# A change to a kernel

A Trainium2 kernel in raw Bass. Each change is traced through the code before it is run; then its result is given, and at the end why.

## The inputs

From the reference program:

~~~python
D_MODEL = 1024
BATCH = 1
SEQ = 512
DEPTH = 1
DEC_BATCH = 8
DEC_SEQ = 4
PAST_LEN = 2048
PAGE_SIZE = 128
HEAD_DIM = 64
HEADS_PER_GROUP = 8
DIL_GROUPS = ((128, 1), (512, 4), (2048, 16))
N_DIL = len(DIL_GROUPS)
N_ATTN_HEADS = N_DIL * HEADS_PER_GROUP
ATTN_WIDTH = N_ATTN_HEADS * HEAD_DIM
ATTN_OUT = HEADS_PER_GROUP * HEAD_DIM
ROT_DIM = HEAD_DIM // 4
ROPE_THETA = 500000.0
QUERY_BLOCK = 128
CONV_WIDTH = D_MODEL
CONV_K = 3
N_EXPERT_GROUPS = 4
EXPERTS_PER_GROUP = 4
TOP_K_IN_GROUP = 2
D_EXPERT = 512
RMS_EPS = 1e-6
IN_COLS = 3 * CONV_WIDTH + 3 * ATTN_WIDTH + 2 * D_MODEL
kernel_name = 'hybrid_conv_dilattn_hmoe_step'
~~~

The reference program's inputs, by name, type and shape:

~~~text
x_prompt: float32 [1, 512, 1024]
x_sample: float32 [8, 4, 1024]
cache_k1: float32 [1, 8, 128, 8, 64]
cache_v1: float32 [1, 8, 128, 8, 64]
cache_k2: float32 [1, 8, 512, 8, 64]
cache_v2: float32 [1, 8, 512, 8, 64]
cache_k3: float32 [1, 8, 2048, 8, 64]
cache_v3: float32 [1, 8, 2048, 8, 64]
state_conv: float32 [1, 8, 2, 1024]
c_prompt: float32 [1, 1024]
c_sample: float32 [8, 1024]
norm1_g: float32 [1, 1024]
norm2_g: float32 [1, 1024]
normf_g: float32 [1024]
w_ada: float32 [1, 1024, 6144]
b_ada: float32 [1, 6144]
w_in: float32 [1, 1024, 9728]
conv_w: float32 [1, 3, 1024]
w_conv_out: float32 [1, 1024, 1024]
w_attn_out: float32 [1, 512, 1024]
w_o: float32 [1, 1024, 1024]
w_rg: float32 [1, 1024, 4]
b_rg: float32 [1, 4]
w_re: float32 [1, 1024, 16]
b_re: float32 [1, 16]
w1: float32 [1, 4, 4, 1024, 512]
w3: float32 [1, 4, 4, 1024, 512]
w2: float32 [1, 4, 4, 512, 1024]
~~~

## The kernel

This version passes the check below. Parts that the changes do not touch are left out, as marked.

~~~python
from contextlib import ExitStack
import concourse.bass as bass
from concourse import mybir
F32 = mybir.dt.float32
F32R = mybir.dt.float32r
BF16 = mybir.dt.bfloat16
U16 = mybir.dt.uint16
I32 = mybir.dt.int32
ALU = mybir.AluOpType
ACT = mybir.ActivationFunctionType
AX = mybir.AxisListType
P = 128
D = 1024
KC = D // P
SEQ = 512
DEC_B, DEC_T = 8, 4
NS = DEC_B * DEC_T
NT = SEQ + NS
HALF = NT // 2
TILES = SEQ // P
HD = 64
HEADS = 8
GROUPS = 3
AC = HEADS * HD // P
WINDOWS = (128, 512, 2048)
SCALE = HD ** -0.5
EPS = 1e-6
NEG = -3.0e38
NE, DE = 16, 512
# ... lines 30 to 41 left out
C_P = 4 * KC
D_P = KC
A0, C0 = B_P, B_P + A_P
D0 = C0 + C_P
N_P = D0 + D_P
RING = 4
# ... lines 48 to 57 stand in the diff
UNITS = TILES
# ... lines 59 to 68 stand in the diff
    prompt_kv = ((k1_p, v1_p), (k2_p, v2_p), (k3_p, v3_p))
# ... lines 70 to 74 left out
    class Region:
        def __init__(self, at):
            self.at = at
        def __call__(self, name, shape, dt=F32):
            n = 2 if dt in (BF16, U16) else 4
            for s in shape[1:]:
                n *= s
            t = nc.alloc_sbuf_tensor_at(name, shape, dt, offset=self.at)
            self.at += -(-n // 32) * 32
            assert self.at <= top, (name, self.at, top)
            return t
    keep = Region(base)
    ident = keep("ident", [P, P])
    small = keep("small", [P, 96])
# ... lines 89 to 95 stand in the diff
    last2 = keep("last2", [P, KC, 2 + 2 * DEC_B])
    stat = keep("stat", [P, 8])
    rstd = keep("rstd", [P, 8])
# ... lines 99 to 101 left out
    adar = Region(yb_at)("adar", [P, RING, 2, BLOCK])
    yb = keep("yb", [P, KC, NT])
    hHi = keep("hHi", [P, KC, NT], F32R)
    hraw = Region(keep.at)("hraw", [P, KC, NT])
    hLo = keep("hLo", [P, KC, NT], F32R)
    wraw = keep("wraw", [P, RING, KC, P])
    whi = keep("whi", [P, RING, KC, P], F32R)
    wlo = keep("wlo", [P, RING, KC, P], F32R)
    c_region = keep.at
    QB = keep("QB", [P, GROUPS, AC, DEC_B, NS])
# ... lines 112 to 139 left out
    nb = r("nb", [P, 2])
# ... lines 141 to 175 left out
    ybHi = Region(toks_at)("ybHi", [P, KC, NT], F32R)
    ybLo = Region(yb_at)("ybLo", [P, KC, NT], F32R)
# ... lines 178 to 189 stand in the diff
    h2_at = r.at
    mixHi = r("mixHi", [P, KC, NT], F32R)
    bcp = r("bcp", [P, KC, P])
    bcs = r("bcs", [P, KC, NS])
    op = r("op", [P, 2, NT])
# ... lines 195 to 232 stand in the diff
    xgT = r("xgT", [P, 2, KC, TS])
# ... lines 234 to 240 left out
    r = Region(h2_at)
    e2Hi = r("e2Hi", [P, FC, D], F32R)
# ... lines 243 to 251 stand in the diff
    yb2 = r("yb2", [P, TILES + 1, D])
    junk3 = r("junk3", [P, D])
    psum = nc.alloc_psum_tensor("psum", [P, 8, 512], F32)
# ... lines 255 to 265 left out
    w1_v = w1[0].rearrange("g e (k p) f -> (g e) p k f", p=P)
    w3_v = w3[0].rearrange("g e (k p) f -> (g e) p k f", p=P)
    w2_v = w2[0].rearrange("g e (k p) f -> (g e) p k f", p=P)
    xp_v = x_prompt[0].rearrange("(n b a) d -> a b n d", b=4, a=TILES)
    yp_v = y_prompt[0].rearrange("(n b a) d -> a b n d", b=4, a=TILES)
    xall_v = x_prompt[0].rearrange("(n b a) d -> b n a d", b=4, a=TILES)
    xs_v = x_sample.rearrange("b q d -> (b q) d")
    ys_v = y_sample.rearrange("b q d -> (b q) d")
    def ada_source(nb, j):
        return wada[:, 2 * j:2 * j + 2, BLOCK * nb:BLOCK * nb + BLOCK]
# ... lines 276 to 294 left out
    SHIFTS = []
# ... lines 296 to 306 left out
        src = caches[0][kv][0, :, DEC_T:].rearrange("b r h d -> b (r h d)")
# ... lines 308 to 348 left out
        c, r_ = divmod(G - SLOTS_B, SLOTS_B)
# ... lines 350 to 353 left out
    with ExitStack() as ctx:
        def sem(name):
            return ctx.enter_context(nc.semaphore(name))
# ... lines 357 to 359 left out
        ada_in = [sem(f"ada_in{k}") for k in range(4)]
# ... lines 361 to 367 left out
        ada_pe = sem("ada_pe")
        ada_ev = sem("ada_ev")
        mrow_done = sem("mrow_done")
        mT_pe = sem("mT_pe")
        sq_done = sem("sq_done")
        ms_done = sem("ms_done")
        sqrt_done = sem("sqrt_done")
# ... lines 375 to 383 left out
        grp = sem("grp")
        bank_free = [sem("bank_free0"), sem("bank_free1")]
# ... lines 386 to 434 left out
        g_lo = sem("g_lo")
        xr_in = sem("xr_in")
        late_in = sem("late_in")
        op_done = sem("op_done")
        opT_pe = sem("opT_pe")
        x2_half = sem("x2_half")
        x2_done = sem("x2_done")
        op_half = sem("op_half")
# ... lines 443 to 455 stand in the diff
        pos_pe = sem("pos_pe")
# ... lines 457 to 462 left out
        e1_in = [sem("e1_in0"), sem("e1_in1")]
        e3_in = [sem("e3_in0"), sem("e3_in1")]
        e2_in = [sem("e2_in0"), sem("e2_in1")]
# ... lines 466 to 505 left out
        def _(sp):
# ... lines 507 to 542 left out
            for m in range(RING, C0):
# ... lines 544 to 546 left out
                if m == RING:
                    sp.wait_ge(ada_pe, len(ADA_FIRST))
# ... lines 549 to 556 stand in the diff
                if m < SHIFTS_AB + RING:
                    dst, src = SHIFTS[m - RING]
                    sp.dma_start(dst, src).then_inc(shift_out, 16)
# ... lines 560 to 583 left out
            with sp.Fori(0, KC - 1) as f:
                for j in range(RING):
                    shift_v3(bass.ds(f, 1), j)
                    sp.wait_ge(lo_done, 4 * f + (C0 + j + 1))
                    src, dst = branch_source(j, bass.ds(f * P + P, P))
                    sp.dma_start(dst, src).then_inc(raw_in[j], 16)
            for m in range(D0, N_P):
# ... lines 591 to 629 stand in the diff
            sp.dma_start(xg[:, 0, :], x_rows[2 * TS:3 * TS, :]).then_inc(xg_in[0], 16)
            with sp.Fori(1, pairs) as jp:
                for q in range(2):
                    e = sp.value_load(tab[0:1, bass.ds(2 * jp + q, 1)], min_val=0, max_val=NE - 1)
                    sp.wait_ge(a_pe, 2 * jp + (q - 1))
                    sp.dma_start(e1[:, q], w1_v[bass.ds(e, 1)].rearrange("e p k f -> (e p) k f")).then_inc(e1_in[q], 16)
# ... lines 636 to 656 left out
        def _(pe):
# ... lines 658 to 666 left out
            def modulation(bank, ring):
                for kk in range(2):
                    for j in range(RING):
                        mm = pe.matmul(psum[NS * j:NS * j + NS, bank, :], cT[:, 2 * j + kk, :], ring[:, j, kk, :],
                                       start=(kk == 0), stop=(kk == 1))
                mm.then_inc(ada_pe, 1)
# ... lines 673 to 698 left out
            for i in range(1, 4):
# ... lines 700 to 712 stand in the diff
                mm.then_inc(grp, 1)
# ... lines 714 to 889 left out
            def mixed_T(f):
                pe.wait_ge(op_done, f + 1)
                if f >= 1:
                    pe.wait_ge(x2_half, f)
                    pe.wait_ge(x2_done, f)
# ... lines 895 to 908 stand in the diff
                    src, rows_n = (bcp, P) if f % 2 else (bcs, NS)
                    for k in range(KC):
# ... lines 911 to 956 stand in the diff
                for s in range(tt + 1):
                    kk = P if s < TILES else NS
                    pe.matmul(psum[0:n, 5, 16 * tt:16 * tt + 16], (ones_b if s < tt else tri_b)[0:kk, 0:n],
                              chosen[0:kk, s, :], start=(s == 0), stop=(s == tt))
            for s in range(TILES + 1):
                kk = P if s < TILES else NS
# ... lines 963 to 976 stand in the diff
            pe.sem_inc(ye_pe, 4)
            pe.sem_inc(xgT_pe, 1)
            def rows_T(slot):
                for k in range(KC):
# ... lines 981 to 987 stand in the diff
                for q in range(2):
# ... lines 989 to 1015 left out
        def _(act):
# ... lines 1017 to 1145 left out
            with act.Fori(0, KC) as f:
                for j in range(RING):
                    split_hi(None, (j + LEAD) % RING, 16 * f + 16 * ((C0 + j + LEAD) // RING + 1), 8 * f + 2 * (C0 + j))
                    for t in range(2):
                        act.wait_ge(grp, 8 * f + (2 * (C0 + j) + t + 1))
# ... lines 1151 to 1153 left out
                            act.wait_ge(g_m1, 2 * f + (t + 3))
# ... lines 1155 to 1180 stand in the diff
            act.activation(rs1[:, 0], rs1[:, 11], ACT.Exp).then_inc(rt_act, 1)
# ... lines 1182 to 1225 left out
        def _(dve):
            local = [0]
            def own(ins):
                local[0] += 1
                ins.then_inc(dve_local, 1)
                dve.wait_ge(dve_local, local[0])
# ... lines 1232 to 1495 left out
            with dve.Fori(0, KC) as f:
                for j in range(RING):
                    split_lo((j + LEAD) % RING, 4 * f + (C0 + j + LEAD + 1))
                    for t in range(2):
# ... lines 1500 to 1502 left out
                        if j == 3:
# ... lines 1504 to 1512 left out
                            dve.tensor_scalar(hi, gmx[:, t, :], 1.0, None, ALU.mult).then_inc(g_hi, 1)
                            dve.wait_ge(g_hi, 2 * f + (t + 1))
                            dve.tensor_tensor(mixLo[:, bass.ds(f, 1), cols].rearrange("p k n -> p (k n)"),
                                              gmx[:, t, :], hi.bitcast(F32), ALU.subtract).then_inc(g_lo, 1)
            own(dve.tensor_scalar(A2[:, :, :], modT[:, 4 * KC:5 * KC, :], 1.0, None, ALU.add))
            own(dve.tensor_tensor(A2[:, :, :], A2[:, :, :], small[:, 56:64].unsqueeze(2).to_broadcast([P, KC, 9]),
# ... lines 1519 to 1525 stand in the diff
                cols = slice(P * f, P * f + P)
                dve.tensor_tensor(x2[:, 0:TILES, cols], psum[:, 2 + f % 2, :].rearrange("p (a n) -> p a n", n=P),
# ... lines 1528 to 1533 stand in the diff
                f = m - D0
# ... lines 1535 to 1537 left out
                for t in range(2):
                    dve.wait_ge(grp, 2 * m + t + 1)
# ... lines 1540 to 1542 left out
                    if t == 1:
                        ins.then_inc(op_half, 1)
                        ins = dve.tensor_tensor(op[:, f % 2, SEQ:NT].rearrange("p (b q) -> p b q", q=DEC_T),
# ... lines 1546 to 1557 stand in the diff
                        dve.tensor_copy(bcp[:, :, :], prm[:, :, 0:1].to_broadcast([P, KC, P])).then_inc(bc_done, 1)
                    else:
# ... lines 1560 to 1606 stand in the diff
            first_best(lg[:, :, 0:4], 0, 3, 2, 3, 4)
# ... lines 1608 to 1618 left out
            for r_ in range(2):
                own(dve.tensor_tensor(onehot[:, r_].rearrange("p t (g e) -> p t g e", g=4),
# ... lines 1621 to 1633 stand in the diff
            own(dve.scalar_tensor_tensor(onehot[:, 3], before, float(TS), ends[:, 5].unsqueeze(1).to_broadcast([P, 5, NE]),
                                         ALU.is_ge, ALU.mult))
            own(dve.tensor_tensor(onehot[:, 3], onehot[:, 3], cst[:, 80:80 + NE].unsqueeze(1).to_broadcast([P, 5, NE]),
# ... lines 1637 to 1646 stand in the diff
            own(dve.tensor_reduce(eidf[:, 0:TABLE], cmpt[:, :, :], AX.X, ALU.add))
# ... lines 1648 to 1653 left out
            own(dve.tensor_reduce(eidf[:, 47:48], eidf[:, 32:32 + more], AX.X, ALU.add))
# ... lines 1655 to 1666 stand in the diff
            dve.wait_ge(rt_act, 2)
# ... lines 1668 to 1674 left out
            def rows_T_copy(slot):
                dve.tensor_copy(xgT[:, slot, 0:4, :].rearrange("p k n -> p (k n)"), psum[:, 0, 0:4 * TS])\
                   .then_inc(xgT_ev, 1)
                dve.tensor_copy(xgT[:, slot, 4:8, :].rearrange("p k n -> p (k n)"), psum[:, 1, 0:4 * TS])\
# ... lines 1679 to 1690 stand in the diff
                        cols = slice(512 * n, 512 * n + 512)
                        dve.wait_ge(hi_done, 4 * jp + (N_P + 2 * q + n + 1))
# ... lines 1693 to 1704 left out
                    dve.tensor_tensor(hidLo[:, q].rearrange("p f n -> p (f n)"), h_q, hi.bitcast(F32),
                                      ALU.subtract).then_inc(g_lo, 1)
                    dve.wait_ge(xgT_pe, 2 * jp + (q + 3))
                    rows_T_copy(1 - q)
# ... lines 1709 to 1715 stand in the diff
                if tt <= TILES:
# ... lines 1717 to 1722 left out
                if tt:
                    dve.wait_ge(f_sq, a + 1)
                    dve.tensor_scalar(stat[0:m, a:a + 1], stat[0:m, a:a + 1], 1.0 / D, EPS, ALU.mult, ALU.add)\
                       .then_inc(ms_done, 1)
# ... lines 1727 to 1733 stand in the diff
        @block.gpsimd
        def _(pool):
            pool.memset(zrow[:, :], 0.0).then_inc(zrow_done, 1)
            pool.wait_ge(ada_pe, len(ADA_FIRST))
# ... lines 1738 to 1793 left out
            for g in range(GROUPS):
                for kv, src in enumerate((kn_rows, vn_rows)):
                    dst = sample_kv[g][kv][0, :, WINDOWS[g] - DEC_T:].rearrange("b q h d -> b (q h d)")
                    pool.dma_start(dst, src[g].rearrange("(b q) n -> b (q n)", q=DEC_T)).then_inc(tail_out, 16)
            pool.wait_ge(lt_ev, 2)
            pool.dma_start(conv_p[0, 0], ltok[0:2, :]).then_inc(conv_out, 16)
            pool.dma_start(conv_s[0].rearrange("b r c -> (b r) c"), ltok[2:18, :]).then_inc(conv_out, 16)
# ... lines 1801 to 1810 stand in the diff
            pairs = pool.value_load(tab[0:1, TABLE:TABLE + 1], min_val=NE // 2, max_val=MAX_PAIRS)
# ... lines 1812 to 1814 left out
            for tt in range(TILES + 1):
                n = P if tt < TILES else NS
                for r_, dst in enumerate((ya, yb2)):
# ... lines 1818 to 1824 stand in the diff
                pool.tensor_tensor(x2[0:n, tt, :], x2[0:n, tt, :], tokt[0:n, 0, :], ALU.mult).then_inc(f_y, 1)
# ... lines 1826 to 1833 left out
def _constants():
# ... lines 1835 to 1868 left out
        own = (new // DEC_T)[None, :] == 4 * half + j[:, None]
# ... lines 1870 to 1876 left out
    small[:, 32:32 + TABLE] = np.arange(TABLE) - NE
# ... lines 1878 to 1889 stand in the diff
    import numpy as _np
# ... lines 1891 to 1904 left out
~~~

## The check

Each version is built for the chip and then run in the instruction-level simulator with its race detector on. The run must end, and the outputs must be finite and agree with the reference within bounds. A version can fail by a data race, a semaphore race, a deadlock, NaN or inf, wrong values, a read of memory that it has not written, or a refusal by the build. The simulator fills memory that was never written with NaN and refuses most reads of bytes that still belong to an earlier tile.

## Change 1, to the kernel above

~~~diff
--- before.py
+++ after.py
@@ -48,10 +48,8 @@
 LEAD = 3
 BLOCK = 512
 ADA_FIRST = (0, 2, 1, 3)
-ADA_MID = (4, 5, 6, 7, 8, 9)
-ADA_LAST = (10, 11)
-ADA_LEAD = 2
-ADA_AT = {5 * i + 3: nb for i, nb in enumerate(ADA_MID)}
+ADA_MID = (4, 5, 6, 7, 8, 9, 10, 11)
+ADA_AT = {4 * i + 3: nb for i, nb in enumerate(ADA_MID)}
 SLOTS_B = 2 * 9
 UNIT_SLOTS = 4
 DEC_G0 = 2 * 46
@@ -59,10 +57,12 @@
 KEYS_P = SEQ + 2 * P
 KEYS_S = 2 * SEQ + P + GROUPS * NS
 ROT = 8
+XA_AT = {3: (0,), 4: (1,), 5: (2, 3), 6: (4, 5), 7: (6,)}
+XA_BANK = (7, 5, 6, 0, 1, 7, 5, 6)
 def _build(nc, x_prompt, x_sample, cache_k1, cache_v1, cache_k2, cache_v2, cache_k3, cache_v3,
            state_conv, c_prompt, c_sample, norm1_g, norm2_g, normf_g, w_ada, b_ada, w_in, conv_w,
            w_conv_out, w_attn_out, w_o, w_rg, b_rg, w_re, b_re, w1, w3, w2,
-           k_ident, k_tri, k_sel, k_small, k_ropec, k_ropes, k_maskp, k_masks,
+           k_ident, k_tri, k_small, k_ropec, k_ropes, k_maskp, k_masks,
            y_prompt, y_sample, k1_p, v1_p, k2_p, v2_p, k3_p, v3_p, conv_p,
            k1_s, v1_s, k2_s, v2_s, k3_s, v3_s, conv_s):
     caches = ((cache_k1, cache_v1), (cache_k2, cache_v2), (cache_k3, cache_v3))
@@ -89,7 +89,7 @@
     fold = keep("fold", [P, 32])
     cT = keep("cT", [P, KC, 32])
     stT = keep("stT", [P, KC, 2 * DEC_B])
-    modT = keep("modT", [P, 5 * KC, 9])
+    modT = keep("modT", [P, 6 * KC, 9])
     mrow = keep("mrow", [P, BLOCK])
     A1 = keep("A1", [P, KC, 9])
     A2 = keep("A2", [P, KC, 9])
@@ -178,12 +178,13 @@
     r = Region(c_region)
     mixLo = r("mixLo", [P, KC, NT], F32R)
     x2_at = r.at
+    oHi = r("oHi", [P, AC, NT], F32R)
+    oLo = r("oLo", [P, AC, NT], F32R)
+    assert r.at >= x2_at + TILES * D * 4
     gyc = r("gyc", [P, 2, HALF])
     gsg = r("gsg", [P, 2, HALF])
     gm1 = r("gm1", [P, 2, HALF])
     gmx = r("gmx", [P, 2, HALF])
-    oHi = r("oHi", [P, AC, NT], F32R)
-    oLo = r("oLo", [P, AC, NT], F32R)
     r = Region(x2_at)
     x2 = r("x2", [P, TILES + 1, D])
     tokt = r("tokt", [P, 3, D])
@@ -195,38 +196,40 @@
     assert r.at <= toks_at
     r = Region(toks_at)
     toks = r("toks", [NS, 3, D])
-    wr = r("wr", [P, KC, 20])
+    wr = r("wr", [P, KC, 32])
     tri = r("tri", [P, P])
     tri_b = r("tri_b", [P, P], BF16)
     ones_b = r("ones_b", [P, P], BF16)
     br = r("br", [P, 20])
     cst = r("cst", [P, 96])
-    sel = r("sel", [P, P + NS])
     sqp = r("sqp", [P, TILES + 1, KC])
-    sqj_at = r.at
     sqj = r("sqj", [P, TILES + 1, P], BF16)
-    lgT = Region(sqj_at)("lgT", [20, 2, P])
+    slotf = r("slotf", [P, 2, 5])
+    sloti = r("sloti", [P, 2, 5], I32)
+    cw = r("cw", [P, 2, 5])
+    shx = r("shx", [P, P + NS])
+    brb = r("brb", [P, 2, 20])
     r = Region(h2_at)
     h2 = r("h2", [P, TILES + 1, D])
     lg_at = r.at
     lg = r("lg", [P, 5, 20])
-    rt = r("rt", [P, 24, 5, 4])
+    rt = r("rt", [P, 14, 5, 4])
     rs1 = r("rs1", [P, 12, 5])
     onehot = r("onehot", [P, 4, 5, NE])
     chosen = r("chosen", [P, 5, NE], BF16)
     cmp6 = r("cmp6", [P, NE, COUNT_STEPS])
     ends = r("ends", [P, 7, NE])
+    upto = Region(r.at)("upto", [P, NE, NE])
     cmpt = r("cmpt", [1, TABLE, NE])
     eidf = r("eidf", [1, TABLE + 16])
     tab = r("tab", [1, TABLE + 4], I32)
-    slotf = r("slotf", [P, 2, 5])
-    sloti = r("sloti", [P, 2, 5], I32)
-    cw = r("cw", [P, 2, 5])
     assert r.at <= toks_at
     r = Region(oT_at)
-    e1 = r("e1", [P, 2, KC, DE])
-    e3 = r("e3", [P, 2, KC, DE])
+    e13 = r("e13", [P, 2, 2, KC, DE])
+    e1, e3 = e13[:, :, 0], e13[:, :, 1]
     e2_at = r.at
+    xa = Region(e2_at - (TILES + 1) * D * 4)("xa", [P, TILES + 1, D])
+    lgr = Region(e2_at - NT * 4)("lgr", [P, NT])
     e2 = r("e2", [P, 2, FC, D])
     h2T_at = r.at
     xg = r("xg", [TS, 2, D])
@@ -243,9 +246,7 @@
     hidHi = r("hidHi", [P, FC, TS], F32R)
     assert r.at <= lg_at
     r = Region(h2T_at)
-    h2T = r("h2T", [P, 2, KC, P])
-    gate2 = r("gate2", [P, D])
-    adar2 = r("adar2", [P, RING, 2, BLOCK])
+    xaT = r("xaT", [P, KC, NT])
     assert r.at <= x2_at
     r = Region(oT_at)
     ya = r("ya", [P, TILES + 1, D])
@@ -443,13 +444,18 @@
         bc_done = sem("bc_done")
         bcT_pe = sem("bcT_pe")
         bcT_ev = sem("bcT_ev")
+        wr_pad = sem("wr_pad")
         ss2_done = sem("ss2_done")
         h2_done = sem("h2_done")
-        h2T_pe = sem("h2T_pe")
-        h2T_ev = sem("h2T_ev")
+        xa_done = sem("xa_done")
+        xaT_pe = sem("xaT_pe")
+        xaT_act = sem("xaT_act")
+        xaT_dve = sem("xaT_dve")
+        shw_pe = sem("shw_pe")
+        shw_ev = sem("shw_ev")
+        lr_pe = sem("lr_pe")
+        lr_ev = sem("lr_ev")
         lg_pe = sem("lg_pe")
-        lgT_ev = sem("lgT_ev")
-        lgT_pe = sem("lgT_pe")
         rt_dve = sem("rt_dve")
         rt_act = sem("rt_act")
         oh_done = sem("oh_done")
@@ -549,8 +555,9 @@
                     for j in range(RING):
                         sp.dma_start(adar[:, j], ada_source(ADA_MID[0], j)).then_inc(ada_in[0], 16)
                 for j in range(RING):
-                    if ADA_AT.get(m - ADA_LEAD - j, ADA_MID[0]) != ADA_MID[0]:
-                        nb = ADA_AT[m - ADA_LEAD - j]
+                    lead = 3 + (j + 1) // 2
+                    if ADA_AT.get(m - lead, ADA_MID[0]) != ADA_MID[0]:
+                        nb = ADA_AT[m - lead]
                         if j == 0:
                             sp.wait_ge(ada_pe, nb)
                         sp.dma_start(adar[:, j], ada_source(nb, j)).then_inc(ada_in[0], 16)
@@ -591,39 +598,35 @@
                 sp.wait_ge(lo_done, m - RING + 1)
                 sp.dma_start(wraw[:, m % RING], piece_source(m)).then_inc(raw_in[m % RING], 16)
                 if m == D0 + RING - 1:
+                    sp.wait_ge(grp, 2 * (D0 - 1))
+                    for a in (0, 2):
+                        for b in range(4):
+                            sp.dma_start(x2[32 * b:32 * b + 32, a:a + 2, :], xall_v[b][:, a:a + 2, :]).then_inc(xr_in, 16)
+                if m == N_P - 2:
                     sp.wait_ge(grp, 2 * D0)
                     sp.wait_ge(g_lo, 2 * KC)
-                    for a in range(TILES):
-                        for b in range(4):
-                            sp.dma_start(x2[32 * b:32 * b + 32, a, :], xp_v[a, b]).then_inc(xr_in, 16)
                     sp.dma_start(x2[0:NS, TILES, :], xs_v).then_inc(xr_in, 16)
+                    sp.wait_ge(wr_pad, 1)
+                    sp.dma_start(wr[:, :, 0:4], w_rg[0].rearrange("(k p) n -> p k n", p=P)).then_inc(late_in, 16)
+                    sp.dma_start(wr[:, :, 4:20], w_re[0].rearrange("(k p) n -> p k n", p=P)).then_inc(late_in, 16)
             sp.dma_start(tri[:, :], k_tri).then_inc(late_in, 16)
             sp.dma_start(cst[:, :], k_small).then_inc(late_in, 16)
-            sp.dma_start(sel[:, :], k_sel).then_inc(late_in, 16)
-            sp.dma_start(wr[:, :, 0:4], w_rg[0].rearrange("(k p) n -> p k n", p=P)).then_inc(late_in, 16)
-            sp.dma_start(wr[:, :, 4:20], w_re[0].rearrange("(k p) n -> p k n", p=P)).then_inc(late_in, 16)
             sp.dma_start(br[:, 0:4], b_rg.to_broadcast([P, 4])).then_inc(late_in, 16)
             sp.dma_start(br[:, 4:20], b_re.to_broadcast([P, 16])).then_inc(late_in, 16)
             sp.dma_start(e1[:, 0], w1_v[0]).then_inc(e1_in[0], 16)
             sp.dma_start(e3[:, 0], w3_v[0]).then_inc(e3_in[0], 16)
-            sp.dma_start(e1[:, 1], w1_v[1]).then_inc(e1_in[1], 16)
             for j in range(RING):
                 shift_v3(slice(KC - 1, KC), j)
             sp.wait_ge(grp, 2 * N_P)
-            sp.dma_start(gate2[0:NS, :], b_ada[0:1, 5 * D:6 * D].to_broadcast([NS, D])).then_inc(late_in, 16)
-            for j in range(RING):
-                sp.dma_start(adar2[:, j], ada_source(ADA_LAST[0], j)).then_inc(ada_in[0], 16)
             sp.dma_start(e2[:, 0], w2_v[0]).then_inc(e2_in[0], 16)
+            sp.dma_start(e2[:, 1], w2_v[1]).then_inc(e2_in[1], 16)
+            sp.wait_ge(h2_done, TILES + 1)
+            sp.dma_start(e1[:, 1], w1_v[1]).then_inc(e1_in[1], 16)
             sp.dma_start(e3[:, 1], w3_v[1]).then_inc(e3_in[1], 16)
-            sp.dma_start(e2[:, 1], w2_v[1]).then_inc(e2_in[1], 16)
-            sp.wait_ge(ada_pe, ADA_LAST[0] + 1)
-            for j in range(RING):
-                sp.dma_start(adar2[:, j], ada_source(ADA_LAST[1], j)).then_inc(ada_in[0], 16)
+            sp.dma_start(tokt[:, 0, :], normf_g.rearrange("(a n) -> a n", a=1).to_broadcast([P, D])).then_inc(late_in, 16)
             sp.wait_ge(disp_out, 160)
             sp.dma_start(xg[:, 0, :], x_rows[0:TS, :]).then_inc(xg_in[0], 16)
             sp.dma_start(xg[:, 1, :], x_rows[TS:2 * TS, :]).then_inc(xg_in[1], 16)
-            sp.wait_ge(h2_done, TILES + 1)
-            sp.dma_start(tokt[:, 0, :], normf_g.rearrange("(a n) -> a n", a=1).to_broadcast([P, D])).then_inc(late_in, 16)
             sp.wait_ge(tab_done, 1)
             pairs = sp.value_load(tab[0:1, TABLE:TABLE + 1], min_val=NE // 2, max_val=MAX_PAIRS)
             sp.wait_ge(xgT_pe, 2)
@@ -700,13 +703,15 @@
                 first_modulation(i)
             pe.wait_ge(xT_ev[0], TILES + 1)
             pe.wait_ge(xT_ev[1], TILES + 1)
-            def project(m, slot, xhi, xlo, t, k_n=KC, free=None, fresh=False):
+            def project(m, slot, xhi, xlo, t, k_n=KC, free=None, fresh=False, mixed=False):
                 if free is not None:
                     pe.wait_ge(bank_free[t], free)
                 cols = slice(HALF * t, HALF * t + HALF)
                 for k in range(k_n):
                     if fresh:
                         pe.wait_ge(hlo_done, k + 1)
+                    if mixed:
+                        pe.wait_ge(g_lo, 2 * k + t + 1)
                     for n, (w, x) in enumerate(((whi, xhi), (wlo, xhi), (whi, xlo))):
                         mm = pe.matmul(psum[:, t, 0:HALF], w[:, slot, k, :], x[:, k, cols],
                                        start=(k == 0 and n == 0), stop=(k == k_n - 1 and n == 2))
@@ -895,14 +900,24 @@
                 for a in range(TILES):
                     pe.transpose(psum[:, 2 + f % 2, P * a:P * a + P], op[:, f % 2, P * a:P * a + P], ident[:, :])
                 pe.transpose(psum[0:NS, 4, 0:P], op[:, f % 2, SEQ:NT], ident[:, :]).then_inc(opT_pe, 1)
+            def rows_shift(f):
+                if f == 5:
+                    pe.wait_ge(late_in, 96)
+                    for kk in range(2):
+                        for j in range(RING):
+                            mm = pe.matmul(psum[NS * j:NS * j + NS, 7, 0:9], wr[:, 4 * kk + j, :],
+                                           modT[:, 3 * KC + 4 * kk + j, :], start=(kk == 0), stop=(kk == 1))
+                    mm.then_inc(shw_pe, 1)
+                if f == 6:
+                    pe.wait_ge(shw_ev, 2)
+                    pe.matmul(psum[:, 7, 32:52], shx[:, 0:P], fold[:, 0:20], start=True, stop=True)
+                    pe.matmul(psum[0:NS, 7, 64:84], shx[:, P:P + NS], fold[:, 0:20], start=True, stop=True)\
+                        .then_inc(shw_pe, 1)
             for m in range(D0, N_P):
                 pe.wait_ge(lo_done, m + 1)
-                if m == D0:
-                    pe.wait_ge(g_lo, 2 * KC)
-                for t in range(2):
-                    project(m, m % RING, mixHi, mixLo, t, free=m)
                 f = m - D0
-                if 1 <= f < 5:
+                project(m, m % RING, mixHi, mixLo, 0, free=m, mixed=(m == D0))
+                if 1 <= f < 7:
                     pe.wait_ge(bc_done, f)
                     if f >= 2:
                         pe.wait_ge(bcT_ev, f - 1)
@@ -911,46 +926,54 @@
                         mm = pe.transpose(psum[0:rows_n, 5 + k // 4, P * (k % 4):P * (k % 4) + P], src[:, k, :],
                                           ident[:, :])
                     mm.then_inc(bcT_pe, 1)
+                rows_shift(f)
                 if f >= 1:
                     mixed_T(f - 1)
+                project(m, m % RING, mixHi, mixLo, 1, free=m, mixed=(m == D0))
+            def channels_T(k):
+                pe.wait_ge(xa_done, k + 1)
+                bank = XA_BANK[k]
+                if k == 0:
+                    pe.wait_ge(shw_ev, 4)
+                elif k < 3:
+                    pe.wait_ge(bcT_ev, 6)
+                elif k < 5:
+                    pe.wait_ge(bank_free[bank], N_P)
+                else:
+                    pe.wait_ge(xaT_act, k - 4)
+                for a in range(TILES):
+                    mm = pe.transpose(psum[:, bank, P * a:P * a + P], xa[:, a, P * k:P * k + P], ident[:, :])
+                mm.then_inc(xaT_pe, 1)
+            channels_T(0)
+            channels_T(1)
             mixed_T(KC - 1)
-            def router(tt):
-                n = P if tt < TILES else NS
-                pe.wait_ge(h2T_ev, tt + 1)
-                if tt >= 2:
-                    pe.wait_ge(lgT_ev, tt - 1)
-                for k in range(KC):
-                    mm = pe.matmul(psum[0:20, 5 + tt % 2, 0:n], wr[:, k, :], h2T[:, tt % 2, k, 0:n],
-                                   start=(k == 0), stop=(k == KC - 1))
-                mm.then_inc(lg_pe, 1)
-            def router_T(tt):
-                n = P if tt < TILES else NS
-                pe.wait_ge(lgT_ev, tt + 1)
-                pe.transpose(psum[0:n, 4, 32 * tt:32 * tt + 20], lgT[:, tt % 2, 0:n], ident[0:20, 0:20])\
-                    .then_inc(lgT_pe, 1)
+            for k in range(2, KC):
+                channels_T(k)
             pe.wait_ge(x2_half, KC)
             pe.wait_ge(x2_done, KC)
-            pe.wait_ge(late_in, 128)
+            for k in range(KC):
+                mm = pe.transpose(psum[:, 4, NS * k:NS * k + NS], xa[0:NS, TILES, P * k:P * k + P], ident[0:NS, 0:NS])
+            mm.then_inc(xaT_pe, 1)
+            def router(kk, bank, at, cols):
+                for j in range(RING):
+                    k = 4 * kk + j
+                    mm = pe.matmul(psum[NS * j:NS * j + NS, bank, at:at + cols.stop - cols.start], wr[:, k, :],
+                                   xaT[:, k, cols], start=(kk == 0), stop=(kk == 1))
+                return mm
+            pe.wait_ge(xaT_act, 4)
+            router(0, 3, 0, slice(0, SEQ))
+            pe.wait_ge(xaT_act, 6)
+            pe.wait_ge(xaT_dve, 2)
+            router(1, 3, 0, slice(0, SEQ)).then_inc(lr_pe, 1)
+            pe.wait_ge(xaT_dve, 3)
+            router(0, 4, 256, slice(SEQ, NT))
+            router(1, 4, 256, slice(SEQ, NT)).then_inc(lr_pe, 1)
             for tt in range(TILES + 1):
                 n = P if tt < TILES else NS
-                pe.wait_ge(h2_done, tt + 1)
-                if tt >= 2:
-                    pe.wait_ge(h2T_ev, tt - 1)
-                for k in range(KC):
-                    mm = pe.transpose(psum[:, 2 * (tt % 2) + k // 4, P * (k % 4):P * (k % 4) + n],
-                                      h2[0:n, tt, P * k:P * k + P], ident[0:n, 0:n])
-                mm.then_inc(h2T_pe, 1)
-                if tt >= 1:
-                    router(tt - 1)
-                if tt >= 2:
-                    router_T(tt - 2)
-            router(TILES)
-            router_T(TILES - 1)
-            router_T(TILES)
-            def last_gate_rows(nb):
-                pe.wait_ge(ada_in[0], 64 * (nb - 2))
-                modulation(2 + nb - ADA_LAST[0], adar2)
-            last_gate_rows(ADA_LAST[0])
+                pe.wait_ge(lr_ev, 1 if tt < TILES else 2)
+                mm = pe.matmul(psum[0:n, 2, 32 * tt:32 * tt + 20], lgr[:, P * tt:P * tt + n], fold[:, 0:20],
+                               start=True, stop=True)
+            mm.then_inc(lg_pe, 1)
             pe.wait_ge(oh_done, 1)
             for tt in range(TILES + 1):
                 n = P if tt < TILES else NS
@@ -963,14 +986,6 @@
                 mm = pe.matmul(psum[:, 6, 0:16], ones_b[0:kk, :], chosen[0:kk, s, :],
                                start=(s == 0), stop=(s == TILES))
             mm.then_inc(pos_pe, 1)
-            last_gate_rows(ADA_LAST[1])
-            pe.wait_ge(mrow_done, len(ADA_FIRST) + 3)
-            def last_gate():
-                for banks, cols, rows_n in (((6, 7), slice(0, P), P), ((3, 5), slice(P, P + NS), NS)):
-                    for n in range(2):
-                        mm = pe.matmul(psum[0:rows_n, banks[n], :], sel[:, cols], gate2[:, 512 * n:512 * n + 512],
-                                       start=True, stop=True)
-                    mm.then_inc(bcT_pe, 1)
             pe.wait_ge(tab_done, 1)
             pairs = pe.value_load(tab[0:1, TABLE:TABLE + 1], min_val=NE // 2, max_val=MAX_PAIRS)
             pe.sem_inc(ab_pe, 2)
@@ -981,7 +996,6 @@
                     mm = pe.transpose(psum[:, k // 4, TS * (k % 4):TS * (k % 4) + TS],
                                       xg[:, slot, P * k:P * k + P], ident[0:TS, 0:TS])
                 mm.then_inc(xgT_pe, 1)
-            last_gate()
             pe.wait_ge(xg_in[0], 16)
             rows_T(0)
             with pe.Fori(0, pairs) as jp:
@@ -1155,26 +1169,33 @@
                         act.activation((gsg if j % 2 else gyc)[:, t, :], psum[:, t, 0:HALF],
                                        ACT.Sigmoid if j % 2 else ACT.Copy).then_inc(bank_free[t], 1)
             split_hi_at(D0 + LEAD)
+            def channels(k):
+                act.wait_ge(xaT_pe, k + 1)
+                act.activation(xaT[:, k, 0:SEQ], psum[:, XA_BANK[k], :], ACT.Copy).then_inc(xaT_act, 1)
             for f in range(KC):
                 if D0 + LEAD + 1 + f < N_P:
                     split_hi_at(D0 + LEAD + 1 + f)
+                if f == KC - 1:
+                    act.activation(rstd[:, TILES + 1:8], stat[:, TILES + 1:8], ACT.Sqrt).then_inc(sqrt_done, 1)
+                    for k in range(4):
+                        channels(k)
                 act.wait_ge(x2_half, f + 1)
                 act.wait_ge(x2_done, f + 1)
                 if f:
                     act.wait_ge(ss2_done, (TILES + 1) * f)
-                for tt in range(TILES + 1):
+                for tt in range(TILES + 1 if f < KC - 1 else 3):
                     n = P if tt < TILES else NS
                     act.activation(sqj[0:n, tt, :], x2[0:n, tt, P * f:P * f + P], ACT.Square,
                                    accum_out=sqp[0:n, tt, f:f + 1]).then_inc(ss2_done, 1)
+            channels(5)
+            channels(7)
             act.wait_ge(ms_done, 2)
+            act.wait_ge(sqrt_done, 2)
             act.activation(rstd[:, :], stat[:, :], ACT.Sqrt).then_inc(sqrt_done, 1)
-            for tt in range(TILES + 1):
-                n = P if tt < TILES else NS
-                act.wait_ge(h2T_pe, tt + 1)
-                if tt >= 2:
-                    act.wait_ge(lg_pe, tt - 1)
-                src = psum[:, 2 * (tt % 2):2 * (tt % 2) + 2, :].rearrange("p b (k n) -> p (b k) n", n=P)
-                act.activation(h2T[:, tt % 2, :, 0:n], src[:, :, 0:n], ACT.Copy).then_inc(h2T_ev, 1)
+            act.wait_ge(lr_pe, 1)
+            act.activation(lgr[:, 0:SEQ], psum[:, 3, :], ACT.Copy).then_inc(lr_ev, 1)
+            act.wait_ge(lr_pe, 2)
+            act.activation(lgr[:, SEQ:NT], psum[:, 4, 256:256 + NS], ACT.Copy).then_inc(lr_ev, 1)
             act.wait_ge(rt_dve, 1)
             act.activation(rt[:, 1], rt[:, 0], ACT.Exp).then_inc(rt_act, 1)
             act.wait_ge(rt_dve, 2)
@@ -1519,7 +1540,7 @@
                                   ALU.mult))
             def residual(f):
                 if f == 0:
-                    dve.wait_ge(xr_in, 16 * (4 * TILES + 1))
+                    dve.wait_ge(xr_in, 16 * 9)
                 dve.wait_ge(opT_pe, f + 1)
                 if f == 0:
                     own(dve.memset(sqp[:, :, :], 1.0))
@@ -1528,6 +1549,12 @@
                                   x2[:, 0:TILES, cols], ALU.add).then_inc(x2_half, 1)
                 dve.tensor_tensor(x2[0:NS, TILES, cols], psum[0:NS, 4, 0:P], x2[0:NS, TILES, cols], ALU.add)\
                    .then_inc(x2_done, 1)
+            def scaled(f):
+                cols = slice(P * f, P * f + P)
+                dve.tensor_tensor(xa[:, 0:TILES, cols], x2[:, 0:TILES, cols],
+                                  tokt[:, 0, cols].unsqueeze(1).to_broadcast([P, TILES, P]), ALU.mult)
+                dve.tensor_tensor(xa[0:NS, TILES, cols], x2[0:NS, TILES, cols], toks[:, 0, cols], ALU.mult)\
+                   .then_inc(xa_done, 1)
             for m in range(D0, N_P):
                 if m + LEAD < N_P:
                     split_lo((m + LEAD) % RING, m + LEAD + 1)
@@ -1546,12 +1573,19 @@
                                                 psum[:, t, n:HALF].rearrange("p (b q) -> p b q", q=DEC_T),
                                                 gate[:, 1:9].unsqueeze(2).to_broadcast([P, DEC_B, DEC_T]), ALU.mult)
                     ins.then_inc(bank_free[t], 1)
+                    if t == 0:
+                        if f == 0:
+                            dve.memset(wr[:, :, 20:32], 0.0).then_inc(wr_pad, 1)
+                        if f >= 1:
+                            residual(f - 1)
+                        for n in XA_AT.get(f, ()):
+                            scaled(n)
                 dve.wait_ge(bank_free[0], m + 1)
                 dve.wait_ge(bank_free[1], m + 1)
                 dve.wait_ge(op_half, f + 1)
                 dve.sem_inc(op_done, 1)
-                if f < 4:
-                    prm = (A2[:, :, :], modT[:, 3 * KC:4 * KC, :])[f // 2]
+                if f < 6:
+                    prm = (A2[:, :, :], modT[:, 3 * KC:4 * KC, :], modT[:, 5 * KC:6 * KC, :])[f // 2]
                     if f >= 2:
                         dve.wait_ge(bcT_pe, f - 1)
                     if f % 2 == 0:
@@ -1560,47 +1594,66 @@
                         dve.tensor_copy(bcs[:, :, :].rearrange("p k (b q) -> p k b q", q=DEC_T),
                                         prm[:, :, 1:9].unsqueeze(3).to_broadcast([P, KC, DEC_B, DEC_T]))\
                            .then_inc(bc_done, 1)
-                if 1 <= f < 5:
+                if 1 <= f < 7:
                     dve.wait_ge(bcT_pe, f)
                     rows_n = P if f % 2 else NS
                     dve.tensor_copy((tokt if f % 2 else toks)[:, (f - 1) // 2, :],
                                     psum[0:rows_n, 5:7, :].rearrange("p b n -> p (b n)")).then_inc(bcT_ev, 1)
-                if f >= 1:
-                    residual(f - 1)
+                    dve.wait_ge(bcT_ev, f)
+                if f == 5:
+                    dve.wait_ge(shw_pe, 1)
+                    dve.tensor_copy(shx[:, 0:P], psum[:, 7, 0:1].to_broadcast([P, P])).then_inc(shw_ev, 1)
+                    dve.tensor_copy(shx[:, P:P + NS].rearrange("p (b q) -> p b q", q=DEC_T),
+                                    psum[:, 7, 1:9].unsqueeze(2).to_broadcast([P, DEC_B, DEC_T])).then_inc(shw_ev, 1)
+                if f == 6:
+                    dve.wait_ge(late_in, 96)
+                    dve.wait_ge(shw_pe, 2)
+                    dve.tensor_tensor(brb[:, 0], psum[:, 7, 32:52], br[:, :], ALU.add).then_inc(shw_ev, 1)
+                    dve.tensor_tensor(brb[0:NS, 1], psum[0:NS, 7, 64:84], br[0:NS, :], ALU.add).then_inc(shw_ev, 1)
             residual(KC - 1)
+            dve.wait_ge(x2_half, KC)
+            dve.wait_ge(x2_done, KC)
+            scaled(KC - 1)
+            for n, k in enumerate((4, 6)):
+                dve.wait_ge(xaT_pe, k + 1)
+                dve.tensor_copy(xaT[:, k, 0:SEQ], psum[:, XA_BANK[k], :]).then_inc(xaT_dve, 1)
+            dve.wait_ge(xaT_pe, KC + 1)
+            dve.tensor_copy(xaT[:, :, SEQ:NT], psum[:, 4, 0:NS * KC].rearrange("p (k n) -> p k n", n=NS))\
+               .then_inc(xaT_dve, 1)
+            dve.wait_ge(ss2_done, (TILES + 1) * (KC - 1) + 3)
+            last = slice(P * (KC - 1), P * KC)
+            for tt in range(3, TILES + 1):
+                n = P if tt < TILES else NS
+                own(dve.tensor_tensor_reduce(out=sqj[0:n, tt, :], in0=x2[0:n, tt, last], in1=x2[0:n, tt, last], scale=1.0,
+                                             scalar=0.0, op0=ALU.mult, op1=ALU.add, accum_out=sqp[0:n, tt, KC - 1:KC]))
+            own(dve.tensor_reduce(stat[:, 0:TILES + 1], sqp[:, :, :], AX.X, ALU.add))
+            dve.tensor_scalar(stat[:, :], stat[:, :], 1.0 / D, EPS, ALU.mult, ALU.add).then_inc(ms_done, 1)
             own(dve.memset(ones_b[:, :], 1.0))
             own(dve.memset(lg[:, :, :], 0.0))
-            dve.wait_ge(late_in, 128)
             own(dve.tensor_copy(tri_b[:, :], tri[:, :]))
-            dve.wait_ge(ss2_done, (TILES + 1) * KC)
-            own(dve.tensor_reduce(stat[:, 0:TILES + 1], sqp[:, :, :], AX.X, ALU.add))
-            dve.tensor_scalar(stat[:, :], stat[:, :], 1.0 / D, EPS, ALU.mult, ALU.add).then_inc(ms_done, 1)
-            dve.wait_ge(sqrt_done, 2)
+            own(dve.tensor_tensor(upto[:, :, :], cst[:, 80:80 + NE].unsqueeze(2).to_broadcast([P, NE, NE]),
+                                  cst[:, 80:80 + NE].unsqueeze(1).to_broadcast([P, NE, NE]), ALU.is_ge))
+            dve.wait_ge(sqrt_done, 3)
             own(dve.reciprocal(rstd[:, :], rstd[:, :]))
-            for tt in range(TILES + 1):
+            def normed(tt):
                 n = P if tt < TILES else NS
-                tab_ = tokt if tt < TILES else toks
-                own(dve.scalar_tensor_tensor(h2[0:n, tt, :], x2[0:n, tt, :], rstd[0:n, tt:tt + 1], tab_[0:n, 0, :],
-                                             ALU.mult, ALU.mult))
-                dve.tensor_tensor(h2[0:n, tt, :], h2[0:n, tt, :], tab_[0:n, 1, :], ALU.add).then_inc(h2_done, 1)
-            for tt in range(TILES + 1):
-                n = P if tt < TILES else NS
-                dve.wait_ge(lg_pe, tt + 1)
-                if tt >= 2:
-                    dve.wait_ge(lgT_pe, tt - 1)
-                dve.tensor_copy(lgT[:, tt % 2, 0:n], psum[0:20, 5 + tt % 2, 0:n]).then_inc(lgT_ev, 1)
-            dve.wait_ge(lgT_pe, TILES + 1)
+                dve.scalar_tensor_tensor(h2[0:n, tt, :], xa[0:n, tt, :], rstd[0:n, tt:tt + 1],
+                                         (tokt if tt < TILES else toks)[0:n, 1, :], ALU.mult, ALU.add).then_inc(h2_done, 1)
+            normed(0)
+            dve.wait_ge(lg_pe, 1)
             own(dve.tensor_tensor(lg[:, 0:TILES, :],
-                                  psum[:, 4, 0:32 * TILES].rearrange("p (t n) -> p t n", n=32)[:, :, 0:20],
-                                  br[:, :].unsqueeze(1).to_broadcast([P, TILES, 20]), ALU.add))
-            own(dve.tensor_tensor(lg[0:NS, TILES, :], psum[0:NS, 4, 32 * TILES:32 * TILES + 20], br[0:NS, :], ALU.add))
+                                  psum[:, 2, 0:32 * TILES].rearrange("p (t n) -> p t n", n=32)[:, :, 0:20],
+                                  rstd[:, 0:TILES].unsqueeze(2).to_broadcast([P, TILES, 20]), ALU.mult))
+            own(dve.tensor_tensor(lg[:, 0:TILES, :], lg[:, 0:TILES, :],
+                                  brb[:, 0].unsqueeze(1).to_broadcast([P, TILES, 20]), ALU.add))
+            own(dve.scalar_tensor_tensor(lg[0:NS, TILES, :], psum[0:NS, 2, 32 * TILES:32 * TILES + 20],
+                                         rstd[0:NS, TILES:TILES + 1], brb[0:NS, 1], ALU.mult, ALU.add))
             tok4 = [P, 5, 4]
             rev = cst[:, 0:4].unsqueeze(1).to_broadcast(tok4)
             def first_best(values, diff, best, mark, pick, key):
                 own(dve.tensor_reduce(rs1[:, best], values, AX.X, ALU.max))
                 own(dve.tensor_tensor(rt[:, diff], values, rs1[:, best].unsqueeze(2).to_broadcast(tok4), ALU.subtract))
-                own(dve.tensor_scalar(rt[:, mark], rt[:, diff], 0.0, None, ALU.is_equal))
-                own(dve.tensor_tensor(rt[:, mark], rt[:, mark], rev, ALU.mult))
+                own(dve.scalar_tensor_tensor(rt[:, mark], rt[:, diff], 0.0, rev, ALU.is_equal, ALU.mult))
                 own(dve.tensor_reduce(rs1[:, key], rt[:, mark], AX.X, ALU.max))
                 own(dve.tensor_tensor(rt[:, pick], rt[:, mark], rs1[:, key].unsqueeze(2).to_broadcast(tok4),
                                       ALU.is_equal))
@@ -1621,13 +1674,14 @@
                                       rt[:, 3].unsqueeze(3).to_broadcast(tok16),
                                       rt[:, 8 if r_ == 0 else 13].unsqueeze(2).to_broadcast(tok16), ALU.mult))
             dve.tensor_tensor(chosen[:, :, :], onehot[:, 0], onehot[:, 1], ALU.add).then_inc(oh_done, 1)
+            normed(1)
             dve.wait_ge(pos_pe, 1)
             own(dve.tensor_tensor(cmp6[:, :, :], psum[:, 6, 0:16].unsqueeze(2).to_broadcast([P, NE, COUNT_STEPS]),
                                   cst[:, 8:8 + COUNT_STEPS].unsqueeze(1).to_broadcast([P, NE, COUNT_STEPS]), ALU.is_gt))
             own(dve.tensor_reduce(ends[:, 0], cmp6[:, :, :], AX.X, ALU.add))
-            for n, sh in enumerate((1, 2, 4, 8)):
-                own(dve.tensor_copy(ends[:, n + 1, 0:sh], ends[:, n, 0:sh]))
-                own(dve.tensor_tensor(ends[:, n + 1, sh:NE], ends[:, n, sh:NE], ends[:, n, 0:NE - sh], ALU.add))
+            own(dve.tensor_tensor(upto[:, :, :], upto[:, :, :], ends[:, 0].unsqueeze(1).to_broadcast([P, NE, NE]),
+                                  ALU.mult))
+            own(dve.tensor_reduce(ends[:, 4], upto[:, :, :], AX.X, ALU.add))
             own(dve.tensor_tensor(ends[:, 5], ends[:, 4], ends[:, 0], ALU.subtract))
             own(dve.tensor_tensor(ends[:, 5], ends[:, 5], cst[:, 64:64 + NE], ALU.add))
             before = psum[:, 5, 0:80].rearrange("p (t n) -> p t n", n=16)
@@ -1637,10 +1691,12 @@
                                   ALU.add))
             own(dve.scalar_tensor_tensor(onehot[:, 3], onehot[:, 3], float(TS), before, ALU.mult, ALU.add))
             for r_ in range(2):
-                own(dve.tensor_tensor(onehot[:, 2], onehot[:, r_], onehot[:, 3], ALU.mult))
-                own(dve.tensor_reduce(slotf[:, r_], onehot[:, 2], AX.X, ALU.add))
-                own(dve.tensor_copy(sloti[:, r_], slotf[:, r_]))
+                own(dve.tensor_tensor(onehot[:, r_], onehot[:, r_], onehot[:, 3], ALU.mult))
+            own(dve.tensor_reduce(slotf[:, :, :], onehot[:, 0:2], AX.X, ALU.add))
+            own(dve.tensor_copy(sloti[:, :, :], slotf[:, :, :]))
             dve.sem_inc(slot_done, 1)
+            for tt in range(2, TILES + 1):
+                normed(tt)
             shape = [1, TABLE, NE]
             own(dve.tensor_tensor(cmpt[:, :, :], ends[0:1, 4].unsqueeze(1).to_broadcast(shape),
                                   cst[0:1, 32:32 + TABLE].unsqueeze(2).to_broadcast(shape), ALU.is_le))
@@ -1655,12 +1711,6 @@
             own(dve.tensor_scalar(eidf[:, 47:48], eidf[:, 47:48], float(NE // 2), None, ALU.add))
             own(dve.tensor_copy(tab[:, TABLE:TABLE + 1], eidf[:, 47:48]))
             dve.sem_inc(tab_done, 1)
-            dve.wait_ge(ada_pe, 12)
-            dve.wait_ge(late_in, 128)
-            rows4 = psum[:, 2:4, :].rearrange("p b n -> p (b n)")
-            dve.tensor_tensor(gate2[0:NS, :], rows4[0:NS, :], gate2[0:NS, :], ALU.add).then_inc(mrow_done, 1)
-            dve.tensor_copy(gate2[NS:2 * NS, :], rows4[NS:2 * NS, :]).then_inc(mrow_done, 1)
-            dve.tensor_copy(gate2[2 * NS:P, :], rows4[2 * NS:P, :]).then_inc(mrow_done, 1)
             dve.wait_ge(rt_act, 1)
             own(dve.tensor_reduce(rs1[:, 5], rt[:, 1], AX.X, ALU.add))
             own(dve.reciprocal(rs1[:, 6], rs1[:, 5]))
@@ -1679,12 +1729,7 @@
                    .then_inc(xgT_ev, 1)
             dve.wait_ge(xgT_pe, 2)
             rows_T_copy(0)
-            dve.wait_ge(bcT_pe, 5)
-            dve.tensor_copy(tokt[:, 2, :], psum[:, 6:8, :].rearrange("p b n -> p (b n)")).then_inc(bcT_ev, 1)
-            dve.wait_ge(bcT_pe, 6)
-            for n, bank in enumerate((3, 5)):
-                dve.tensor_copy(toks[:, 2, 512 * n:512 * n + 512], psum[0:NS, bank, :]).then_inc(bcT_ev, 1)
-            dve.wait_ge(bcT_ev, 7)
+            dve.wait_ge(bcT_ev, 6)
             with dve.Fori(0, pairs) as jp:
                 for q in range(2):
                     for n in range(2):
@@ -1709,7 +1754,7 @@
                     dve.wait_ge(ye_pe, 4 * jp + (2 * q + 6))
                     dve.wait_ge(ye_out[q], 16 * jp + 16)
                     dve.tensor_copy(yev[:, q, 512:1024], psum[0:TS, 7, :]).then_inc(ye_ev1, 1)
-            dve.wait_ge(late_in, 144)
+            dve.wait_ge(late_in, 112)
             for tt in range(TILES + 2):
                 a = tt - 1
                 m = P if a < TILES else NS
@@ -1727,7 +1772,7 @@
                 if tt <= TILES:
                     own(dve.tensor_tensor(ya[0:n, tt], ya[0:n, tt], tab_[0:n, 2, :], ALU.mult))
                 if tt:
-                    dve.wait_ge(sqrt_done, a + 3)
+                    dve.wait_ge(sqrt_done, a + 4)
                     dve.reciprocal(rstd[0:m, a:a + 1], rstd[0:m, a:a + 1]).then_inc(rec_done, 1)
                 if tt <= TILES:
                     dve.tensor_tensor(x2[0:n, tt, :], x2[0:n, tt, :], ya[0:n, tt], ALU.add).then_inc(f_mix, 1)
@@ -1801,10 +1846,10 @@
             pool.wait_ge(conv_out, 32)
             pool.wait_ge(xz_out, 16 * ZERO_N)
             pool.wait_ge(slot_done, 1)
-            pool.wait_ge(h2_done, TILES + 1)
             for r_ in range(2):
                 for tt in range(TILES + 1):
                     n = P if tt < TILES else NS
+                    pool.wait_ge(h2_done, tt + 1)
                     pool.indirect_dma_start(x_rows, bass.IndirectOffsetOnAxis(sloti[0:n, r_, tt:tt + 1], 0),
                                             h2[0:n, tt, :], None).then_inc(disp_out, 16)
             pool.wait_ge(tab_done, 1)
@@ -1818,7 +1863,7 @@
                     pool.indirect_dma_start(dst[0:n, tt], None, y_rows,
                                             bass.IndirectOffsetOnAxis(sloti[0:n, r_, tt:tt + 1], 0))\
                         .then_inc(yg_in[tt], 16)
-            pool.wait_ge(late_in, 144)
+            pool.wait_ge(late_in, 112)
             for tt in range(TILES + 1):
                 n = P if tt < TILES else NS
                 pool.wait_ge(xn_done, TILES + 2 + tt)
@@ -1878,12 +1923,8 @@
     small[:, 64:64 + NE] = NE - 1 - np.arange(NE)
     small[:, 80:80 + NE] = np.arange(NE)
     bf = lambda a: (np.ascontiguousarray(a).view(np.uint32) >> 16).astype(np.uint16)
-    sel = np.zeros((P, P + NS), np.float32)
-    for j in range(RING):
-        sel[NS * j, 0:P] = 1
-        sel[NS * j + 1 + np.arange(NS) // DEC_T, P + np.arange(NS)] = 1
     return {
-        "k_ident": np.eye(P, dtype=np.float32), "k_tri": np.triu(np.ones((P, P), np.float32), 1), "k_sel": sel,
+        "k_ident": np.eye(P, dtype=np.float32), "k_tri": np.triu(np.ones((P, P), np.float32), 1),
         "k_small": small, "k_ropec": ropec, "k_ropes": ropes, "k_maskp": bf(maskp), "k_masks": bf(masks),
     }
 def kernel(**inputs):
~~~

### Trace

1. The hunks, in the diff's order.
- Constants: `ADA_MID` gains blocks 10 and 11, `ADA_AT` has step 4, `XA_AT` and `XA_BANK` are new, and `k_sel` goes.
- SBUF: `modT` has 6*KC. `oHi`/`oLo` move to `x2_at`. `wr` is 32 wide. `slotf`, `sloti`, `cw`, `shx`, `brb` sit at `toks_at`. `upto` aliases `cmpt`. `e13` merges `e1` and `e3`. `xa` and `lgr` are placed below `e2_at`. `xaT` replaces `h2T`, `gate2`, `adar2`.
- Semaphores: `wr_pad`, `xa_done`, `xaT_*`, `shw_*`, `lr_*`.
- SP: earlier `x2`, `wr` loads, new `late_in` totals, later `e1[:,1]`.
- PE: `rows_shift`, `channels_T`, a router on unnormalised rows, no last gate.
- ACT: `channels`, an early Sqrt, `lgr` copies.
- DVE: `scaled`, shift folding, `normed`, prefix sums by `upto`.
- Pool: per-tile `h2_done`. Host: no `sel`.

2. DMA counts. `late_in` gets wr twice, tri, cst, br twice: 6*16 = 96, then `tokt[:, 0]` makes 112; the waits name 96 and 112. `xr_in` gets 2*4 prompt loads and one sample load, 9*16, as `dve.wait_ge(xr_in, 16 * 9)` asks. Both agree.

3. Does the early `x2` load overwrite live `oHi`/`oLo`? Each is 4*544*4 = 8704 bytes, 17408 together; four prompt rows take 16384. The load waits `grp, 2 * (D0 - 1)`, thus through piece D0-2. The copy line uses Sigmoid for odd j, so D0-1 is a gate piece; the piece operands are in left-out lines, but the even pieces are the branch outputs. The sample row, bytes 16384 to 20480, waits for `grp, 2 * D0` and `g_lo, 2 * KC`. Nothing printed contradicts the order.

4. Space at `toks_at`: 12288 + 1024 + 512 + 256 + 256 + 96 + 384 + 160 + 1280 + 64 + 64 + 64 + 640 + 160 = 17248 bytes, against `ybHi`'s 17408 at the same place. The tail fits in an area already in use.

5. Can the new waits cycle? SP at N_P-2 waits `wr_pad`, raised by DVE at f = 0. PE at f = 5 waits `late_in` 96, for loads SP issues at N_P-2 and after its loop without waiting for later pieces. DVE at f = 5 needs `shw_pe` 1, which PE raises before the second half of that piece. DVE's `residual(f - 1)` needs `opT_pe` f; `mixed_T(f - 1)` needs `op_done` f, raised in DVE's previous trip. For f = 7, ACT's `channels(0..3)` needs `xa_done` up to 4, `shw_ev` 4, `bcT_ev` 6, `bank_free` N_P and PE's `mixed_T(7)`, which asks `op_done` 8, `x2_half` 7 and `x2_done` 7. No cycle.

6. PSUM banks in `channels_T`. k = 0 uses bank 7 after `shw_ev` 4; k = 1, 2 use 5, 6 after `bcT_ev` 6; k = 3, 4 use 0, 1 after `bank_free` N_P; k = 5, 6, 7 reuse 7, 5, 6 after `xaT_act` 1, 2, 3. ACT drains 0, 1, 2, 3, 5, 7, so those counts name the right channels. Router half 0 waits `xaT_act` 4; half 1 waits 6 and `xaT_dve` 2. Bank 4's second use waits `xaT_dve` 3. Covered.

7. Accumulation. `router` starts in quadrants 0, 32, 64, 96 with kk = 0 and adds with kk = 1; the 32-wide `wr` fills each quadrant. The Trainium skill's PSUM page says that a first matmul clears the bits of its bank in the quadrants it writes, so the four groups are independent. The `fold` products each start and stop alone. Pad columns come from the memset.

8. Does ACT's write of `xaT` meet PE's last project? PE issues `channels_T(0)` after `project(m, ..., 1)`, and matmuls complete in program order by the skill's TensorE page; `channels(0)` waits `xaT_pe` 1. Ordered.

9. Sqrt counts: the early `rstd[:, TILES + 1:8]` gives `sqrt_done` 2, the full one 3, then `a + 4`. DVE's rewrite of `stat` waits for 38 `ss2_done`, raised by ACT after the early Sqrt was issued, and ACT is FIFO. The three plus two split of the last Square covers five tiles.

10. Now the addresses of `xa` and `lgr`. `Region(e2_at - (TILES + 1) * D * 4)` puts `xa` at e2_at - 20480, five rows of 4096 bytes; row 4, the sample row, is e2_at - 4096 to e2_at. `Region(e2_at - NT * 4)` puts `lgr` at e2_at - 2176 to e2_at. The overlap starts 1920 bytes into row 4, thus `xa[:, 4, 480:1024]`.

11. Is that part of `xa` dead when `lgr` is written? ACT writes `lgr[:, 0:SEQ]` on all 128 partitions after `lr_pe` 1, and `lgr[:, SEQ:NT]` after 2. PE's transposes of `xa[0:NS, TILES, ...]` precede `lr_pe`, so they see good data. But `normed(tt)` reads `xa[0:n, tt, :]` too. Order on DVE: `normed(0)`, `dve.wait_ge(lg_pe, 1)`, `normed(1)` after `oh_done`, then `for tt in range(2, TILES + 1): normed(tt)` after `slot_done`. `lg_pe` follows PE's read of `lgr`, which follows `lr_ev` 2. So `normed(4)` always comes after both `lgr` writes.

12. The effect, if the read passes: rows 0 to 31 of `h2[:, 4]`, the 32 sample tokens, take channels 480 to 1023 from partial logits (partitions 0 to 19) or padding zeros (20 to 31) in place of scaled x2. Only about 47 percent of each row is right. The access is ordered by `lr_ev` and `lg_pe`, so no race; the bytes are written, through `lgr`, and finite. Those rows go out by `indirect_dma_start` to the experts, while routing itself, computed from good `xaT`, stays right. The expert outputs for sample tokens change, and with them `y_sample`. Rows 0 to 3 of `xa` lie below the overlap.

13. `e1[:, 1]` and `e3[:, 1]` reload this area only after `h2_done` 5, so they add nothing.

14. Weighing: waits, counts and banks traced here hold. The overlay of `lgr` on the sample row of `xa` happens on every schedule and, if the read passes, yields finite, wrong expert inputs. The forecast is wrong values in the sample output.

Verdict before the run: it gives wrong values (chance of passing: 5 in 100).

### Result

The version failed with a data race.

~~~text
RaceCondition: Single-core race (core 0)
READ(x2_126) without proper synchronization with prior op WRITE(x2_126) which is DVE instruction #829, but this READ is only synchronized with DVE instructions through #827.
Prior Instruction I-9298 : DVE TensorTensor wait:S[opT_pe]>=6 out=[dt.float32@x2_126_set+640:[[5120, 128], [1024, 4], [1, 128]]] in=[dt.float32@psum_set+1536:[[4096, 128], [1, 512]], dt.float32@x2_126_set+640:[[5120, 128], [1024, 4], [1, 128]]] op=AluOpType.add  update:S[x2_half]++1
Current Instruction I-9302 : DVE TensorTensor out=[dt.float32@xa_159_set+640:[[5120, 128], [1024, 4], [1, 128]]] in=[dt.float32@x2_126_set+640:[[5120, 128], [1024, 4], [1, 128]], dt.float32@tokt_127_set+640:[[3072, 128], [0, 4], [1, 128]]] op=AluOpType.mult 
~~~

## Trying a fix

DVE #829, the prior `TensorTensor`, is the prompt add of `residual(5)`: it waits `opT_pe` 6 and writes x2 at offset 640, channels 5*128 on. The current instruction, two `scaled(4)` operations later, is the first of `scaled(5)`; its read is ordered only through #827. At f = 6, `residual(f - 1)` directly precedes `XA_AT` entries (4, 5), with no wait between. f = 7 repeats the slip with block 6, and the sample rows hang likewise on `x2_done`. `scaled` itself can wait for both counts of its block, which serves every call. Separately, trace steps 10 and 11 hold: `lgr` overlays row 4 of `xa` before `normed(4)` reads it. `lgr` must lie below `xa`, inside the late-loaded `e1[:, 1]`.

~~~diff
--- before.py
+++ after.py
@@ -230,5 +230,5 @@
     e2_at = r.at
     xa = Region(e2_at - (TILES + 1) * D * 4)("xa", [P, TILES + 1, D])
-    lgr = Region(e2_at - NT * 4)("lgr", [P, NT])
+    lgr = Region(e2_at - (TILES + 1) * D * 4 - NT * 4)("lgr", [P, NT])
     e2 = r("e2", [P, 2, FC, D])
     h2T_at = r.at
@@ -1551,4 +1551,6 @@
                    .then_inc(x2_done, 1)
             def scaled(f):
+                dve.wait_ge(x2_half, f + 1)
+                dve.wait_ge(x2_done, f + 1)
                 cols = slice(P * f, P * f + P)
                 dve.tensor_tensor(xa[:, 0:TILES, cols], x2[:, 0:TILES, cols],
~~~

Each `scaled(f)` follows the issue of `residual(f)`, so its waits are met without later work, and extra increments come in order after the counted ones. `lgr` now spans bytes 42880 to 45056 of `e13`, above `e3[:, 0]` and below `xa`; `e1[:, 1]` loads only after `h2_done` 5. The risk is an older user of those bytes in left-out lines, or a further fault hidden by the early stop; a pass is still the likelier end. Chance of passing: 83 in 100.

The patched version passed the check.

The run confirms that the patched version passes; it was not run on a chip. The waits in `scaled` cure the race at f = 6 and f = 7. They give up DVE's run-ahead from `residual` into those blocks. The try says "`lgr` must lie below `xa`", but any bytes free at that time would serve. No run tested the move of `lgr` alone. The two waits printed before `scaled(KC - 1)` are now duplicates and could go.

## Why change 1 failed

The rule stands in the Trainium skill's VectorE page: DRAIN does not make a same-engine read after write safe. Before the change, DVE's only reads of `x2` near `residual` were those of `residual` itself, of columns that DVE had not yet written; the `h2` loop came after `dve.wait_ge(ss2_done, (TILES + 1) * KC)`, which follows ACT's waits on both residual counts.

That page also measured that one intervening DVE operation removes the stale read. Three stand here (the sample add of `residual(5)`, which the try left out of its count, and the two of `scaled(4)`) and one at f = 7, so a chip would likely be unharmed, though those measurements used other operations.

The trace in hindsight. No step visited the reads of `x2` in `scaled`. Step 5 named "DVE's `residual(f - 1)` needs `opT_pe` f" but tested it only for a cycle, and step 14 then said that the waits traced hold. Program order on DVE was silently taken as enough for `scaled`. Running `XA_AT` beside `residual(f - 1)` would have shown the missing wait, and the diff's own `dve.wait_ge(x2_half, KC)` before `scaled(KC - 1)` hinted at it.

Steps 10 and 11 stand by the printed arithmetic. That is a second fault which no run showed: the race stopped the first run, and the patched version no longer has the overlay. The race was the fault reported because it comes earlier.

To carry over. When a change makes an engine read what it wrote itself, run the schedule table by hand and find, for each index, the wait or explicit drain that orders the reader after the writer, a wait be it on the writer's own count or on a later one; the queue's order is neither.
